# A change to a kernel

A Trainium2 kernel in raw Bass. Each change is traced through the code before it is run; then its result is given, and at the end why.

## The inputs

From the reference program:

~~~python
D_MODEL = 1024
BATCH = 1
SEQ = 512
DEPTH = 1
DEC_BATCH = 8
DEC_SEQ = 8
PAST_LEN = 1024
PAGE_SIZE = 128
C_CONV = 512
CONV_K = 31
N_HEADS = 8
N_KV = 2
HEAD_DIM = 64
HPG = N_HEADS // N_KV
CMP_BLOCK = 32
CMP_STRIDE = 16
CMP_RATIO = CMP_BLOCK // CMP_STRIDE
SEL_BLOCK = 64
N_SEL = 16
WINDOW = 512
Q_BLOCK = 128
ROPE_THETA = 10000.0
FORCE_BONUS = 1000.0
NEG_INF = -1e30
N_GROUPS = 4
EXP_PER_GROUP = 8
N_EXPERTS = N_GROUPS * EXP_PER_GROUP
TOP_K_IN_GROUP = 2
D_EXPERT = 128
EPS = 1e-6
KV_W = N_KV * HEAD_DIM
IN_SPLITS = (2 * C_CONV, N_HEADS * HEAD_DIM, KV_W, KV_W, KV_W, KV_W, KV_W, KV_W, 3 * N_HEADS, 2 * D_MODEL)
IN_COLS = sum(IN_SPLITS)
kernel_name = 'hybrid_conformer_nsa_hmoe_step'
~~~

The reference program's inputs, by name, type and shape:

~~~text
x_prompt: float32 [1, 512, 1024]
x_sample: float32 [8, 8, 1024]
cache_k_cmp: float32 [1, 80, 128, 2, 64]
cache_v_cmp: float32 [1, 80, 128, 2, 64]
cache_k_sel: float32 [1, 80, 128, 2, 64]
cache_v_sel: float32 [1, 80, 128, 2, 64]
state_k_win: float32 [1, 8, 512, 2, 64]
state_v_win: float32 [1, 8, 512, 2, 64]
state_conv: float32 [1, 8, 30, 512]
page_table: int32 [8, 8]
g_mix: float32 [1, 1024]
w_in: float32 [1, 1024, 4376]
w_dw: float32 [1, 31, 512]
b_dw: float32 [1, 512]
conv_norm_g: float32 [1, 512]
conv_norm_b: float32 [1, 512]
w_conv_out: float32 [1, 512, 1024]
w_ck1: float32 [1, 32, 64, 64]
b_ck1: float32 [1, 64]
w_ck2: float32 [1, 64, 64]
w_cv1: float32 [1, 32, 64, 64]
b_cv1: float32 [1, 64]
w_cv2: float32 [1, 64, 64]
w_nsa_out: float32 [1, 512, 1024]
w_o: float32 [1, 1024, 1024]
g_ffn: float32 [1, 1024]
w_rg: float32 [1, 1024, 4]
b_rg: float32 [1, 4]
w_re: float32 [1, 1024, 32]
b_re: float32 [1, 32]
w_gate: float32 [1, 32, 1024, 128]
w_up: float32 [1, 32, 1024, 128]
w_down: float32 [1, 32, 128, 1024]
g_final: float32 [1024]
~~~

## The kernel

This version passes the check below. Parts that the changes do not touch are left out, as marked.

~~~python
from contextlib import ExitStack
import numpy as np
import concourse.bass as bass
from concourse import mybir
F32 = mybir.dt.float32
BF16 = mybir.dt.bfloat16
I32 = mybir.dt.int32
U16 = mybir.dt.uint16
U32 = mybir.dt.uint32
ALU = mybir.AluOpType
ACT = mybir.ActivationFunctionType
AX = mybir.AxisListType
P = 128
D = 1024
KD = D // P
SEQ, DB, DS = 512, 8, 8
NS_TOK = DB * DS
T = SEQ + NS_TOK
# ... lines 19 to 25 left out
HD = 64
NKV = 2
HPG = 4
NH = NKV * HPG
PAST = 1024
PAGE = 128
NPG = PAST // PAGE
NPHYS = DB * NPG * 5 // 4
# ... lines 34 to 37 left out
NCP = (SEQ - 32) // 16 + 1
NCS = (PAST + DS - 32) // 16 + 1
STR_S = DB * PAST // 16
STR_P = SEQ // 16
STR = STR_S + STR_P
# ... lines 43 to 50 left out
KVN = MG0 - KV0
# ... lines 52 to 57 left out
ORDER += [("own", 0), ("q", 0), ("w1", 0), ("w1own", 0), ("raw", 1, 0), ("raw", 1, 1), ("q", 1), ("w2", 0), ("rope", 0),
          ("raw", 1, 2), ("raw", 1, 3), ("q", 2), ("raw", 1, 4), ("raw", 1, 5), ("rope", 1), ("raw", 1, 6), ("raw", 1, 7), ("own", 1), ("rope", 2),
          ("w1", 1), ("w1own", 1), ("q", 3), ("w2", 1), "w2own", ("rope", 3)]
# ... lines 61 to 63 left out
def pair_gates(p):
    return [27 + p] if p + 1 < DB // 2 else [27 + p, 28 + p]
for p in range(DB // 2):
    more = p + 1 < DB // 2
    ORDER += [("sel", p)] + [("turn", p - 1)] * (p > 0) + [("keys", p + 1, n) for n in (2, 0, 1)] * more + [("small", p + 1)] * more + [("mg", n) for n in pair_gates(p)]
    ORDER += [("pt", p), ("pt2", p)] + [("pcn", p + 1)] * more + [("out", p)] + [("imp", p + 1), ("head", p + 1)] * more
ORDER += [("turn", DB // 2 - 1)]
assert len(set(ORDER)) == len(ORDER)
JOB = {name: n for n, name in enumerate(ORDER)}
HOMES = {"sel": 0, "pt": 0, "small": 1, "pt2": 1, "imp": 1, "pcn": 2, "head": 2, "out": 3, "turn": 3}
PLACE, USED = [], [0] * SLOTS
for n, name in enumerate(ORDER):
# ... lines 76 to 90 left out
JOB.update({name: J_OUT + 2 * KD + n for n, name in enumerate(LATE)})
# ... lines 92 to 103 left out
def build(nc, a):
    o = a["outs"]
    with ExitStack() as ctx:
# ... lines 107 to 111 left out
        def slot(j):
            return ps[:, home_of(j)[0], :]
# ... lines 114 to 125 left out
        def claim(pe, j, it=None, per=0, after=()):
            wants = [want(x, it, per, 1) for x in after]
            if home_of(j)[1]:
                wants.append(want(j, it, per, 0))
            highest(pe, emptied, wants)
        def take(eng, *jobs, it=None, per=0):
            highest(eng, filled, [want(j, it, per, 1) for j in jobs])
        def result_of(eng, *jobs, it=None, per=0):
            highest(eng, emptied, [want(j, it, per, 1) for j in jobs])
        def fill(ins, j):
            ins.then_inc(filled[home_of(j)[0]], 1)
        def give(ins, j):
            ins.then_inc(emptied[home_of(j)[0]], 1)
        PAIRS = DB // 2
# ... lines 140 to 163 left out
        keep2 = sb("keep2", [P, CC * (PAD + SEQ) + CC * DB * (PAD + DS) + 2 * T])
# ... lines 165 to 168 left out
        gS = sb("gS", [P, DB // 2, 3])
# ... lines 170 to 184 left out
        b1 = sb("b1", [HD, 2])
        w2 = sb("w2", [HD, 2, HD])
        pidx = sb("pidx", [P, DB // 2 + 2 * DB], I32)
        gidx = sb("gidx", [P, DB // 2 + 2 * DB], I32)
# ... lines 189 to 212 left out
        vcS = cut(0, DB, P, parts=HD, base=k3)
        kcT = cut(1024, STR, base=k3)
# ... lines 215 to 218 left out
        kcB = cut(3808, 2 * STR_P, base=k3)
        vcB = cut(3872, P, parts=2 * STR_P, base=k3)
# ... lines 221 to 227 left out
        aS = cut(CC * (PAD + SEQ), CC, DB, PAD + DS, base=k2)
        kT = cut(CC * (PAD + SEQ) + CC * DB * (PAD + DS), 2, T, base=k2)
# ... lines 230 to 239 left out
        cprod = cut(9216, CC, DB, TAPS)
        XT = cut(0, NKV, KD, STR, base=mg_flat)
        raw = [cut(2048 * s, 16, P) for s in range(2)]
        w1 = cut(4096, KD, P)
        upper = cut(0, NKV, STR, parts=HD, base=oT_flat)
        pre = cut(2 * STR, NKV, STR, parts=HD, base=oT_flat)
# ... lines 246 to 252 left out
        PcT = cut(3072, 512, parts=2 * STR_P)
        Pc = [cut(3584 + 256 * s, QT * NKV, STR_P) for s in range(2)]
# ... lines 255 to 267 left out
        PW = PAST + WIN + 2 * DS + NCS
        CMP0 = PW - NCS
# ... lines 270 to 302 left out
        which_g, which = cut(8330, NT, 8, base=mg_flat).bitcast(U32), cut(8370, NT, 8, base=mg_flat).bitcast(U32)
# ... lines 304 to 354 left out
        s_upper = sem("s_upper")
# ... lines 356 to 425 left out
        N_KVOUT = 4 + 4 + 2 * DB
# ... lines 427 to 436 left out
        consts = [
            (gffn2[:, :], a["g_ffn"].rearrange("l (p k) -> (l p) k", p=P)),
            (b1[:, 0:1], a["b_ck1"].rearrange("l e -> e l")),
            (b1[:, 1:2], a["b_cv1"].rearrange("l e -> e l")),
# ... lines 441 to 451 left out
        idx_loads = [(pidx[n * 64:(n + 1) * 64, r:r + 1], pt[2 * r + n, :].unsqueeze(1).to_broadcast([NPG, 8]).unsqueeze(2)) for n in range(2) for r in range(DB // 2)]
        quad_pt = pt.rearrange("b (h p) -> p (b h)", h=2)
        idx_loads += [(pidx[n * 32:(n + 1) * 32, DB // 2:], quad_pt[n:n + 1, :].to_broadcast([32, 2 * DB])) for n in range(4)]
        ALL_CONST = 16 * len(consts)
        firsts, at = [(ident[:, :], a["c_ident"])], 0
# ... lines 457 to 493 left out
        cscores = cbank[:, 0:QT * NKV * STR_P].rearrange("p (n k) -> p n k", k=STR_P)
        cstat = [stats[:, 16 * NU + 24 * c:16 * NU + 24 * c + 24].rearrange("p (s n) -> p s n", s=3) for c in range(HPG)]
        @block.sync
        def _(sp):
# ... lines 498 to 512 left out
            def compress_weights(name):
                for r in range(2):
                    sp.dma_start(w1[:, :, r * HD:(r + 1) * HD],
# ... lines 516 to 528 left out
            take(sp, JOB["w1own", 0])
# ... lines 530 to 581 left out
            def gate_up(x, e=None):
                for n, name in enumerate(("w_gate", "w_up")):
# ... lines 584 to 641 left out
                    return
                more_of[x] = used, e = over(x)
                freed(x, 1)
                sp.nop(nofuse=True)
                with sp.If(used < NE):
                    gate_up(x, e)
                with sp.Else():
                    sp.sem_inc(s_we[x % HOMES_W], 32)
            def next_down(x):
                freed(x, 3)
                if x not in more_of:
                    down(x)
                    return
                used, e = more_of[x]
                sp.nop(nofuse=True)
                with sp.If(used < NE):
                    down(x, e)
                with sp.Else():
                    sp.sem_inc(s_wd[x % HOMES_W], 16)
            for x in range(HOMES_W, 2 * NUSUAL):
                if x == 2 * MID:
                    sp.wait_ge(s_eid, 2)
                next_gate_up(x)
                if x - 2 >= HOMES_W:
                    next_down(x - 2)
            next_down(2 * NUSUAL - 2)
            next_down(2 * NUSUAL - 1)
            more = more_blocks(sp)
            with sp.If(more < NE):
                for x in range(2 * NUSUAL, 2 * NPAIR):
                    _, e = over(x)
                    freed(x, 1)
                    gate_up(x, e)
                    freed(x, 3)
                    down(x, e)
            for s in range(2):
                sp.wait_ge(s_ye[s], 16 * ((NUSUAL + 1 - s) // 2))
            with sp.If(more < NE):
                for s in range(2):
                    sp.wait_ge(s_ye[s], 16 * ((NPAIR + 1 - s) // 2))
            for i in LAST_TILES:
                sp.dma_start(got[0][0:TS[i], i, :], a["yscratch"][i * P:i * P + TS[i], :]).then_inc(s_got[i], 16)
            for n, i in enumerate(FINALS[:-1]):
                sp.wait_ge(s_final, n + 1)
                sp.dma_start(o["y_prompt"][0, i * P:(i + 1) * P, :], h[:, i, :]).then_inc(s_out, 16)
            for n, c in enumerate(HALVES):
                sp.wait_ge(s_final, NT + n)
                sp.dma_start(o["y_sample"].rearrange("b t d -> (b t) d")[:, c], h[0:NS_TOK, QT, c]).then_inc(s_out, 16)
            sp.wait_ge(s_out, 16 * (NT + 1))
            sp.wait_ge(s_kvout, 16 * N_KVOUT)
            sp.wait_ge(s_cso, 16 * (1 + DB))
            sp.wait_ge(s_kcout, 32)
# ... lines 694 to 699 stand in the diff
            return halves(slot(j))[:, :, 0:T // 2]
        def scales_by_tile(pool, st, n):
            for i in range(NT):
                pool.wait_ge(s_sq, NT * n + i + 1)
                c = slice(i, i + 1)
                st.do(nc.gpsimd.tensor_scalar(rs[:, n, c], ss[:, n, c], 1.0 / D, EPS, ALU.mult, ALU.add))
                nc.gpsimd.tensor_tensor(rs[:, n, c], rs[:, n, c], mhalf[:, c], ALU.pow).then_inc(s_pow, 1)
        def spread(copy, how, j, u):
            for q in range(2):
                for g in range(NKV):
                    v = slot(j)[g * HD:(g + 1) * HD, :].rearrange("p (k q s) -> p k q s", q=2, s=P)[:, :, q, :]
                    k0 = (u % 2) * (KD // 2)
                    last = copy(XT[q * HD:(q + 1) * HD, g, k0:k0 + KD // 2, (u // 2) * P:(u // 2 + 1) * P], v, *how)
            return last
        def spread_own(copy, how, j):
            for q in range(2):
                for g in range(NKV):
                    v = slot(j)[g * HD:(g + 1) * HD, 0:512].rearrange("p (k q s) -> p k q s", q=2, s=STR_P)[:, :, q, :]
                    last = copy(XT[q * HD:(q + 1) * HD, g, :, STR_S:STR], v, *how)
            return last
        @block.gpsimd
        def _(pool):
            st = Steps(pool, s_pool)
            nc.gpsimd.memset(ss[:, :, :], 1.0).then_inc(s_pads, 1)
            st.do(nc.gpsimd.memset(mhalf[:, :], -0.5))
            nc.gpsimd.memset(aP[:, :, 0:PAD], 0.0).then_inc(s_pads, 1)
            nc.gpsimd.memset(pre, 0.0).then_inc(s_pads, 1)
            nc.gpsimd.memset(kcB[:, :], 0.0).then_inc(s_pads, 1)
            nc.gpsimd.memset(vcB[:, :], 0.0).then_inc(s_pads, 1)
            scales_by_tile(pool, st, 0)
            pool.wait_ge(s_const, ALL_CONST)
            for dst, src in idx_loads:
                with nc.allow_non_contiguous_dma(reason="a few words"):
                    pool.dma_start(dst, src).then_inc(s_idx, 16)
            def rope(i):
                result_of(pool, JOB["kv", i])
                r = on(h, i)
                x = kv[r, i, 2 * P:6 * P].rearrange("p (s x) -> p s x", x=2 * P)[:, :, 0:P].rearrange("p s (g h e) -> p s g h e", g=NKV, h=2)
                y = rot[r, i, :, :].rearrange("p s (g h e) -> p s g h e", g=NKV, h=2)
                full = [TS[i], 2, NKV, 32]
                for g in range(NKV):
                    co = cosR[r, i, :].unsqueeze(1).to_broadcast([TS[i], 2, 32])
                    si = sinR[r, i, :].unsqueeze(1).to_broadcast([TS[i], 2, 32])
                    t0, t1 = rtmp[r, 0, :, g, :], rtmp[r, 1, :, g, :]
                    nc.gpsimd.tensor_tensor(t0, x[:, :, g, 0, :], co, ALU.mult)
                    st.do(nc.gpsimd.tensor_tensor(t1, x[:, :, g, 1, :], si, ALU.mult))
                    st.do(nc.gpsimd.tensor_tensor(y[:, :, g, 0, :], t0, t1, ALU.subtract))
                    nc.gpsimd.tensor_tensor(t0, x[:, :, g, 1, :], co, ALU.mult)
                    st.do(nc.gpsimd.tensor_tensor(t1, x[:, :, g, 0, :], si, ALU.mult))
                    ins = nc.gpsimd.tensor_tensor(y[:, :, g, 1, :], t0, t1, ALU.add)
                    if g == 0:
                        st.do(ins)
# ... lines 752 to 756 left out
            nc.gpsimd.tensor_scalar(gidx[:, 0:DB // 2], pidx[:, 0:DB // 2], float(PAGE // 16), pmod[:, 0:1], ALU.mult, ALU.add)
            st.do(nc.gpsimd.tensor_scalar(gidx[:, DB // 2:], pidx[:, DB // 2:], float(PAGE // 4), pmod[:, 1:2], ALU.mult, ALU.add))
# ... lines 759 to 778 left out
            for b in range(DB):
# ... lines 780 to 791 left out
            for b in range(DB):
# ... lines 793 to 796 left out
            def own_strides(n):
                pool.dma_start(own_rows[n][0:STR_P, :, :], o[("k_cmp_p", "v_cmp_p")[n]][0, 0].rearrange("(s r) g d -> s r (g d)", r=16)).then_inc(s_raw[0] if n == 0 else s_own, 16)
# ... lines 799 to 804 left out
            take(pool, JOB["own", 0])
# ... lines 806 to 808 left out
            for b in range(DB):
# ... lines 810 to 816 left out
            def gather(name, dst, b, s):
                for half in range(2):
                    n = DB // 2 + 2 * b + half
                    pool.indirect_dma_start(dst[:, half * 4:(half + 1) * 4, :].rearrange("p a b -> p (a b)"), None, quads_of[name],
                                            bass.IndirectOffsetOnAxis(ap=gidx[:, n:n + 1], axis=0)).then_inc(s, 16)
            conv_done(pool)
            pool.wait_ge(s_cso, 16 * (1 + DB))
# ... lines 824 to 869 left out
            def rows_in(p):
                pool.indirect_dma_start(xe[p % 4], None, a["xscratch"][0:T, :], bass.IndirectOffsetOnAxis(ap=slots_of[:, 0, blocks_of(p):blocks_of(p) + 1], axis=0),
                                        bounds_check=T - 1, oob_is_err=False).then_inc(s_xe[p % 4], 16)
            def rows_out(p):
                result_of(pool, J_MOE + 4 * p + 2, J_MOE + 4 * p + 3)
                pool.indirect_dma_start(a["yscratch"][0:2 * T, :], bass.IndirectOffsetOnAxis(ap=slots_of[:, 1, blocks_of(p):blocks_of(p) + 1], axis=0), ye[p % 2], None,
                                        bounds_check=2 * T - 1, oob_is_err=False).then_inc(s_ye[p % 2], 16)
            def rows_of(p0, p1):
                for p in range(p0, min(p0 + 4, p1)):
                    if p >= 4:
                        take(pool, J_MOE + 4 * (p - 4))
                    rows_in(p)
                for p in range(p0, p1):
                    if p + 4 < p1:
                        take(pool, J_MOE + 4 * p)
                        rows_in(p + 4)
                    rows_out(p)
            rows_of(0, NUSUAL)
            pool.wait_ge(s_eid, 2)
            more = more_blocks(pool)
            with pool.If(more < NE):
                rows_of(NUSUAL, NPAIR)
        @block.scalar
        def _(act):
            for dst, src in firsts:
                with nc.allow_non_contiguous_dma(reason="small vectors, once"):
                    act.dma_start(dst, src).then_inc(s_first, 16)
            act.wait_ge(s_pads, 1)
            for i in range(NT):
                act.wait_ge(s_x_tile[i], 16)
                nc.scalar.activation(xs[on(xs, i), i, :], h[on(h, i), i, :], ACT.Square, accum_out=ss[on(ss, i), 0, i:i + 1]).then_inc(s_sq, 1)
            for dst, src in consts:
                with nc.allow_non_contiguous_dma(reason="small vectors, once"):
                    act.dma_start(dst, src).then_inc(s_const, 16)
            result_of(act, JOB["kv", QT - 1])
            act.dma_start(tok(o["k_cmp_p"]), kv[:, 0:QT, 0:P]).then_inc(s_kcout, 16)
            act.dma_start(tok(o["v_cmp_p"]), kv[:, 0:QT, P:2 * P]).then_inc(s_kcout, 16)
            result_of(act, JOB["kv", QT])
            for i in range(NT):
                nc.scalar.activation(gates[on(kv, i), i, :], kv[on(kv, i), i, 6 * P:KVN], ACT.Sigmoid).then_inc(s_gates, 1)
            def gate_sigmoid(c):
                j = JOB["gs", c]
                take(act, j)
                if c >= 2:
                    result_of(act, JOB["ga", c - 2])
                give(nc.scalar.activation(halves(sg[c % 2]), tokens(j), ACT.Sigmoid), j)
            def spread_raw(n, *us):
                for u in us:
                    j = JOB["raw", n, u]
                    take(act, j)
                    give(spread(nc.scalar.activation, (ACT.Copy,), j, u), j)
            def spread_raw_own(n):
                j = JOB["own", n]
# ... lines 923 to 934 stand in the diff
            def queries(c):
                j = JOB["q", c]
                take(act, j)
                nc.scalar.activation(halves(qT[:, c, :]), tokens(j), ACT.Copy, scale=HD ** -0.5)
                give(nc.scalar.activation(qs[:, 0, c, :], tokens(j)[:, 1, T // 2 - NS_TOK:], ACT.Copy, scale=HD ** -0.5), j)
            gate_sigmoid(0)
            spread_raw(0, 0)
            gate_sigmoid(1)
            spread_raw(0, 1, 2)
            gate_sigmoid(2)
            spread_raw(0, 3, 4)
            gate_sigmoid(3)
            spread_raw(0, 5, 6, 7)
            j = JOB["cso"]
            take(act, j)
            nc.scalar.activation(cso[0:PAD, 0, :], slot(j)[0:PAD, 0:C], ACT.Copy)
            give(nc.scalar.activation(cso[0:NS_TOK, 1, :], slot(j)[0:NS_TOK, C:2 * C], ACT.Copy), j)
            spread_raw_own(0)
            queries(0)
            upper_halves(0)
            compress_silu(0)
            spread_raw(1, 0, 1)
            queries(1)
            spread_raw(1, 2, 3)
            queries(2)
            spread_raw(1, 5, 7)
            upper_halves(1)
            compress_silu(1)
            queries(3)
            j = JOB["w2", 1]
            take(act, j)
            give(nc.scalar.activation(vcS[:, :, :].rearrange("p b n -> p (b n)"), slot(j)[0:HD, :], ACT.Copy), j)
            def merge_gate(n, src):
                half = T // 2
                return nc.scalar.activation(mgT[:, n // 2, (n % 2) * half:(n % 2 + 1) * half], src[:, 0:half], ACT.Sigmoid)
            def merge_gates(*ns):
                for n in ns:
                    j = JOB["mg", n]
                    take(act, j)
                    give(merge_gate(n, slot(j)), j)
            def exps(u):
                x = unit[u]
                act.wait_ge(s_max, u + 1)
                if u >= 3:
                    for g in range(NKV):
                        act.wait_ge(s_turned[g], u - 2)
                for g in range(NKV):
                    for b in range(x.n_br):
                        k = slice(b * x.nk, (b + 1) * x.nk)
                        nc.scalar.activation(x.prob[:, g, k], x.scores[:, g, k], ACT.Exp, bias=x.stat(0)[:, g, b:b + 1],
                                             accum_out=x.stat(1)[:, g, b:b + 1]).then_inc(s_exp, 1)
            def cmp_exps(c):
                act.wait_ge(s_cless, c + 1)
                nc.scalar.activation(Pc[c % 2], Pc[c % 2], ACT.Exp).then_inc(s_cexp, 1)
            def cmp_turned(c):
# ... lines 990 to 992 left out
                nc.scalar.activation(PcT, cbank[0:2 * STR_P, :], ACT.Copy).then_inc(s_cpt, 1)
            def probs_turned(u):
# ... lines 995 to 998 left out
                nc.scalar.activation(x.prob_t[:, 1, 0:x.width], turned[1][:, 0:x.width], ACT.Copy).then_inc(s_pt[1], 1)
            def heads_out(c):
                act.wait_ge(s_pv, (c + 1) * PER_C)
                nc.scalar.activation(oT[:, c, 0:SEQ], obank, ACT.Copy).then_inc(s_oT, 1)
# ... lines 1003 to 1016 left out
            def keys_turned(pair, n):
                j = JOB["keys", pair, n]
                take(act, j)
                give(nc.scalar.activation(ksT[0] if n == 0 else kwT.rearrange("p b n -> p (b n)"), slot(j), ACT.Copy), j)
            def new_keys(pair, lo, hi, bias, total):
                return nc.scalar.activation(Ps[pair % 2][:, CMP0 - 2 * DS + lo:CMP0 - 2 * DS + hi], snew[pair % 2][:, lo:hi], ACT.Exp,
                                            bias=sv[pair % 2][:, bias:bias + 1], accum_out=sv[pair % 2][:, total:total + 1])
            def small_exps(pair):
# ... lines 1025 to 1027 left out
                nc.scalar.activation(Ps[pair % 2][:, CMP0:PW], slot(j)[:, 528:528 + NCS], ACT.Exp, bias=v[:, 0:1], accum_out=v[:, 24:25]).then_inc(s_expc, 1)
                give(nc.scalar.activation(Ps[pair % 2][:, PAST:PAST + WIN], slot(j)[:, 0:WIN], ACT.Exp, bias=v[:, 3:4], accum_out=v[:, 11:12]), j)
                new_keys(pair, DS, 2 * DS, 3, 12)
            def cmp_turned(pair):
                j = JOB["pcn", pair]
                take(act, j)
                give(nc.scalar.activation(pcT[0:NCS, :], slot(j)[0:NCS, 0:P], ACT.Copy), j)
# ... lines 1035 to 1038 left out
            give(nc.scalar.activation(halves(rstd), tokens(j), ACT.Copy), j)
# ... lines 1040 to 1049 left out
            give(nc.scalar.activation(halves(rstd), tokens(j), ACT.Copy), j)
# ... lines 1051 to 1062 left out
            def turned_out(pair):
# ... lines 1064 to 1066 left out
                for g in range(NKV):
                    r = slice(g * HD, (g + 1) * HD)
                    src = slot(j)[r, 0:P].rearrange("p (b x) -> p b x", b=2)[:, :, g * 32:(g + 1) * 32].rearrange("p b (c t) -> p b c t", t=DS)
                    last = nc.scalar.activation(oT[r, :, at:at + 2 * DS].rearrange("p c (b t) -> p b c t", t=DS), src, ACT.Copy)
                give(last, j)
            def sample_pair(pair):
# ... lines 1073 to 1089 left out
                nc.scalar.activation(PTs[:, 8:12, :].rearrange("p a b -> p (a b)"), slot(j)[:, 0:512], ACT.Copy)
                nc.scalar.activation(PTn[0:DS, 0:2, :].rearrange("p a b -> p (a b)"), slot(j)[0:DS, 512:768], ACT.Copy)
                give(nc.scalar.activation(PTn[0:NCS, 2, :], slot(j)[0:NCS, 768:896], ACT.Copy), j)
# ... lines 1093 to 1100 left out
            nc.scalar.activation(codes[:, :, 1, :], in_block, ACT.Copy, scale=q_id).then_inc(s_onehot, 1)
# ... lines 1102 to 1111 left out
            def results(p):
# ... lines 1113 to 1115 left out
                for half in range(2):
                    take(act, j + 2 + half)
                    give(nc.scalar.activation(ye[p % 2][:, half * 512:(half + 1) * 512], slot(j + 2 + half)[:, 0:512], ACT.Copy), j + 2 + half)
# ... lines 1119 to 1135 left out
            for n, i in enumerate(FINALS):
# ... lines 1137 to 1145 left out
        def _(dve):
# ... lines 1147 to 1160 left out
            def keys_values(i):
# ... lines 1162 to 1165 left out
                else:
                    half = KVN // 2
                    V.tensor_copy(kv[0:NS_TOK, i, 0:half], slot(j)[0:NS_TOK, 0:half])
                    give(V.tensor_copy(kv[0:NS_TOK, i, half:], slot(j)[NS_TOK:P, 512:512 + half]), j)
# ... lines 1170 to 1175 left out
            row_scaled(4)
            keys_values(0)
            row_turned(2)
            row_turned(3)
            keys_values(1)
            row_turned(4)
            for i in (2, 3, 4):
                keys_values(i)
            def gated(c):
                j = JOB["ga", c]
                take(dve, j)
                result_of(dve, JOB["gs", c])
                half = T // 2
                V.tensor_tensor(aP[:, c, PAD:PAD + half], tokens(j)[:, 0, :], sg[c % 2][:, 0:half], ALU.mult)
                V.tensor_tensor(aP[:, c, PAD + half:], tokens(j)[:, 1, 0:SEQ - half], sg[c % 2][:, half:SEQ], ALU.mult)
                give(V.tensor_tensor(anew[:, c, :], tokens(j)[:, 1, SEQ - half:], sg[c % 2][:, SEQ:T], ALU.mult), j)
            def keys_turned(s):
                j = JOB["kt", s]
                take(dve, j)
                give(V.tensor_copy(kT[:, s, :], slot(j)[:, 0:T]), j)
            def tap(c, k):
                if k == 0:
                    result_of(dve, JOB["ga", c])
                    V.tensor_scalar(cv[:, c, 0:SEQ], aP[:, c, 0:SEQ], wdw[:, c, 0:1], bdw[:, c:c + 1], ALU.mult, ALU.add).then_inc(s_tap[c], 1)
                else:
                    dve.wait_ge(s_tap[c], k)
                    V.scalar_tensor_tensor(cv[:, c, 0:SEQ], aP[:, c, k:k + SEQ], wdw[:, c, k:k + 1], cv[:, c, 0:SEQ], ALU.mult, ALU.add).then_inc(s_tap[c], 1)
            def conv(c, k0, k1):
                for k in range(k0, k1):
                    tap(c, k)
            def conv_two(c, k, c2, k2, n):
                for i in range(n):
                    tap(c, k + i)
                    tap(c2, k2 + i)
            def spread_raw(n, u):
                j = JOB["raw", n, u]
                take(dve, j)
                give(spread(V.tensor_copy, (), j, u), j)
            def conv_sample(t0, t1):
                if t0 == 0:
                    dve.wait_ge(s_anew, CC)
                    result_of(dve, JOB["ga", CC - 2], JOB["ga", CC - 1])
                weights = wdw[:, :, :].unsqueeze(2).to_broadcast([P, CC, DB, TAPS])
                new = cv[:, :, SEQ:T].rearrange("p c (b t) -> p c b t", t=DS)
                for t in range(t0, t1):
                    if t:
                        dve.wait_ge(s_prod, 2 * t)
                    V.tensor_tensor(cprod, aS[:, :, :, t:t + TAPS], weights, ALU.mult).then_inc(s_prod, 1)
                    dve.wait_ge(s_prod, 2 * t + 1)
                    V.tensor_reduce(new[:, :, :, t], cprod, AX.X, ALU.add).then_inc(s_prod, 1)
                if t1 == DS:
                    dve.wait_ge(s_prod, 2 * DS)
# ... lines 1228 to 1249 stand in the diff
                st.do(V.tensor_tensor(qtmp[:, 1, :], qT[:, c, :], cosT[:, :], ALU.mult))
                take(dve, j)
                give(V.tensor_tensor(halves(qtmp[:, 0, :]), tokens(j), halves(sinT[:, :]), ALU.mult), j)
                result_of(dve, j)
                V.tensor_tensor(qrot[:, c, :], qtmp[:, 0, 0:SEQ], qtmp[:, 1, 0:SEQ], ALU.add).then_inc(s_qrot, 1)
                st.do(V.tensor_tensor(qs[:, 1, c, :], qtmp[:, 0, SEQ:T], qtmp[:, 1, SEQ:T], ALU.add))
            j = JOB["cst"]
            take(dve, j)
            for c in range(CC):
                at = (c // 2) * 512 + (c % 2) * 240
                last = V.tensor_copy(aS[:, c, :, 0:PAD], slot(j)[:, at:at + DB * PAD].rearrange("p (b k) -> p b k", k=PAD))
            give(last, j)
            j = JOB["wdw"]
            take(dve, j)
            give(V.tensor_copy(wdw[:, :, :].rearrange("p c k -> p (c k)"), slot(j)[:, 0:CC * TAPS]), j)
            dve.wait_ge(s_const, ALL_CONST)
            dve.wait_ge(s_gates, NT)
            gc = gates[:, 0, :].rearrange("p (h r) -> p h r", r=3)[:, :, 0]
            V.tensor_scalar(gc, gc, anyok[:, 0:1], None, ALU.mult).then_inc(s_anyok, 1)
            dve.wait_ge(s_pads, 2)
            result_of(dve, JOB["cst"], JOB["wdw"])
            gated(0)
            keys_turned(0)
            conv(0, 0, 20)
            gated(1)
            keys_turned(1)
            conv_two(0, 20, 1, 0, 11)
            gated(2)
            conv_two(1, 11, 2, 0, 11)
            gated(3)
            conv_two(1, 22, 2, 11, 9)
            conv_two(2, 20, 3, 0, 9)
            compress_pre(0)
            conv_two(2, 29, 3, 9, 2)
            conv(3, 11, 22)
            j = JOB["w2", 0]
            take(dve, j)
            dve.wait_ge(s_pads, 5)
            for g in range(NKV):
                r = slice(g * HD, (g + 1) * HD)
                V.tensor_copy(kcB[r, g * STR_P:(g + 1) * STR_P], slot(j)[r, STR_S:STR])
            give(V.tensor_copy(kcT[:, :], slot(j)[:, 0:STR]), j)
            rotated(0)
            conv(3, 22, TAPS)
            spread_raw(1, 4)
            rotated(1)
            spread_raw(1, 6)
            j = JOB["own", 1]
            take(dve, j)
            give(spread_own(V.tensor_copy, (), j), j)
            rotated(2)
            conv_sample(0, 5)
# ... lines 1302 to 1305 left out
            for g in range(NKV):
                r = slice(g * STR_P, (g + 1) * STR_P)
# ... lines 1308 to 1329 left out
            wide_c = lambda v: v.unsqueeze(2).to_broadcast([P, QT * NKV, STR_P])
# ... lines 1331 to 1362 left out
            def small_maxima(pair):
                j, v = JOB["small", pair], sv[pair % 2]
                take(dve, j)
                V.tensor_reduce(v[:, 0:1], slot(j)[:, 528:528 + NCS], AX.X, ALU.max, negate=True)
# ... lines 1367 to 1370 left out
            def cmp_scaled(pair):
# ... lines 1372 to 1374 left out
                V.tensor_scalar(pcn[:, 0:NCS], Ps[pair % 2][:, CMP0:PW], v[:, 20:21], None, ALU.mult).then_inc(s_pcn, 1)
# ... lines 1376 to 1389 left out
            def selected_maxima(pair):
                j, x, v = JOB["sel", pair], imp[pair % 2], sv[pair % 2]
                take(dve, j)
                for hf in range(2):
                    sl = slot(j)[:, hf * 512:(hf + 1) * 512].rearrange("p (r b n) -> p r b n", r=4, n=16)
                    dropped = x[:, 4, hf * 8:(hf + 1) * 8].unsqueeze(1).unsqueeze(3).to_broadcast([P, 4, 8, 16])
                    ins = V.tensor_tensor(sl, sl, dropped, ALU.add)
# ... lines 1397 to 1400 left out
            def scaled(pair):
# ... lines 1402 to 1406 left out
                dve.wait_ge(s_gs, 16 * DB)
                st.do(V.tensor_tensor(v[:, 32:35], v[:, 28:31], gS[:, pair, :], ALU.mult))
                for lo, hi, c in ((0, PAST, 1), (PAST, PAST + WIN, 2), (CMP0 - 2 * DS, CMP0 - DS, 1), (CMP0 - DS, CMP0, 2), (CMP0, PW, 0)):
                    V.tensor_scalar(x[:, lo:hi], x[:, lo:hi], v[:, 32 + c:33 + c], None, ALU.mult).then_inc(s_scaled, 1)
# ... lines 1411 to 1462 left out
            for m in range(KD):
# ... lines 1464 to 1467 left out
                give(V.tensor_tensor(halves(mt[:, 0, :]), tokens(j), halves(mgT[:, m, :]), ALU.mult), j)
                take(dve, j2)
                give(V.tensor_tensor(halves(mt[:, 1, :]), tokens(j2), halves(mgT[:, KD + m, :]), ALU.mult), j2)
# ... lines 1471 to 1610 left out
            for n, i in enumerate(ON_PE):
# ... lines 1612 to 1662 left out
        def _(pe):
            mm = nc.tensor.matmul
            tr = nc.tensor.transpose
            def project(j, weights, x, n_k):
                claim(pe, j)
                for b in range(2):
                    for k in range(n_k):
                        last = mm(tokens(j)[:, b, :], weights(k), halves(x[:, k, :])[:, b, :], start=k == 0, stop=k == n_k - 1)
                fill(last, j)
            pe.wait_ge(s_first, 16 * len(firsts))
            j = JOB["vecs"]
            fill(tr(slot(j)[:, 0:N_VEC], vec_rows[:, :], ident[0:N_VEC, 0:N_VEC]), j)
            def row_turned(i):
                j, n = JOB["norm", i], TS[i]
                pe.wait_ge(s_xs, i + 1)
                claim(pe, j)
                for k in range(KD):
                    last = tr(slot(j)[:, k * P:k * P + n], xs[0:n, i, k * P:(k + 1) * P], ident[0:n, 0:n])
                fill(last, j)
            def keys_values(i):
                j = JOB["kv", i]
                result_of(pe, JOB["norm", i])
                claim(pe, j)
                if i < QT:
                    for lo, hi in ((0, 512), (512, KVN)):
                        for k in range(KD):
                            if i == 0 and lo == 0 and k % 2 == 0:
                                pe.wait_ge(s_wkv[k // 2], 16)
                            last = mm(slot(j)[:, lo:hi], xT[:, k, i * P:(i + 1) * P], wkv[:, k, lo:hi], start=k == 0, stop=k == KD - 1)
                else:
                    half = KVN // 2
                    for k in range(KD):
                        for b in range(2):
                            last = mm(slot(j)[b * NS_TOK:(b + 1) * NS_TOK, b * 512:b * 512 + half], xT[:, k, SEQ:T], wkv[:, k, b * half:(b + 1) * half],
                                      start=k == 0, stop=k == KD - 1)
                fill(last, j)
            row_turned(0)
            row_turned(1)
            keys_values(0)
            row_turned(2)
            row_turned(3)
            keys_values(1)
            row_turned(4)
            for i in (2, 3, 4):
                keys_values(i)
            j = JOB["cst"]
            pe.wait_ge(s_cst, 32)
            claim(pe, j)
            for c in range(CC):
                for half in range(2):
                    at = (c // 2) * 512 + (c % 2) * 240 + half * 120
                    last = tr(slot(j)[:, at:at + 120], cst[0:120, half, c * P:(c + 1) * P], ident[0:120, 0:120])
            fill(last, j)
            j = JOB["wdw"]
            claim(pe, j)
            for c in range(CC):
                last = tr(slot(j)[:, c * TAPS:(c + 1) * TAPS], wdr[:, c * P:(c + 1) * P], ident[0:TAPS, 0:TAPS])
            fill(last, j)
            def glu(name, c):
                n = 2 * c + ("gs", "ga").index(name)
                pe.wait_ge(s_wring[n % 4], 16 * (n // 4 + 1))
                project(JOB[name, c], lambda k: wring[n % 4][:, k, :], xT, KD)
            def keys_turned(s):
                j = JOB["kt", s]
                claim(pe, j)
                pe.wait_ge(s_rope, NT)
                for i in range(NT):
                    last = tr(slot(j)[:, i * P:i * P + TS[i]], rot[on(h, i), i, s, :], ident[on(h, i), on(h, i)])
                fill(last, j)
            def raw_turned(n, *us):
                for u in us:
                    r = u // 2
                    j = JOB["raw", n, u]
                    if u % 2 == 0:
                        pe.wait_ge(s_raw[r % 2], 16 * (r // 2 + 1) + (48 if r % 2 == 0 else 32) * n)
                    claim(pe, j)
                    for k in range(KD):
                        last = tr(slot(j)[:, k * P:(k + 1) * P], raw[r % 2][:, (u % 2) * KD + k, :], ident[:, :])
                    fill(last, j)
            def own_turned(n):
                j = JOB["own", n]
                src = (raw[0], raw_own)[n]
                pe.wait_ge(*((s_raw[0], 48) if n == 0 else (s_own, 16)))
                claim(pe, j)
                for k in range(16):
# ... lines 1748 to 1767 stand in the diff
            def rotated(c):
                j = JOB["rope", c]
                result_of(pe, JOB["q", c])
                claim(pe, j)
                for b in range(2):
                    last = mm(tokens(j)[:, b, :], perm[:, :], halves(qT[:, c, :])[:, b, :], start=True, stop=True)
                fill(last, j)
            glu("gs", 0)
            glu("ga", 0)
            raw_turned(0, 0)
            keys_turned(0)
            glu("gs", 1)
            raw_turned(0, 1)
            glu("ga", 1)
            raw_turned(0, 2)
            keys_turned(1)
            glu("gs", 2)
            raw_turned(0, 3)
            glu("ga", 2)
            raw_turned(0, 4)
            glu("gs", 3)
            raw_turned(0, 5)
            glu("ga", 3)
            raw_turned(0, 6, 7)
            j = JOB["cso"]
            claim(pe, j)
            for c in range(CC):
                result_of(pe, JOB["ga", c])
            for c in range(CC):
                tr(slot(j)[0:PAD, c * P:(c + 1) * P], aP[:, c, SEQ:SEQ + PAD], ident[:, :])
                last = tr(slot(j)[0:NS_TOK, C + c * P:C + (c + 1) * P], anew[:, c, :], ident[:, :])
            fill(last, j)
            own_turned(0)
            pe.wait_ge(s_const, ALL_CONST)
            queries(0)
            compress_first(0)
            raw_turned(1, 0, 1)
            queries(1)
            j = JOB["w2", 0]
            pe.wait_ge(s_silu, 1)
            claim(pe, j)
            for g in range(NKV):
                r = slice(g * HD, (g + 1) * HD)
                mm(slot(j)[r, 0:512], w2[:, 0, :], upper[:, g, 0:512], start=True, stop=True)
                last = mm(slot(j)[r, 512:STR], w2[:, 0, :], upper[:, g, 512:STR], start=True, stop=True)
            fill(last, j)
            rotated(0)
            raw_turned(1, 2, 3)
            queries(2)
            raw_turned(1, 4, 5)
            rotated(1)
            raw_turned(1, 6, 7)
# ... lines 1820 to 1825 left out
            claim(pe, j)
            for b in range(DB):
                for g in range(NKV):
                    last = mm(slot(j)[0:HD, b * P + g * HD:b * P + (g + 1) * HD], upper[:, g, b * HD:(b + 1) * HD], w2[:, 1, :], start=True, stop=True)
            fill(last, j)
            j = JOB["w2own"]
            claim(pe, j)
            for g in range(NKV):
                last = mm(slot(j)[g * STR_P:(g + 1) * STR_P, g * HD:(g + 1) * HD], upper[:, g, STR_S:STR], w2[:, 1, :], start=True, stop=True)
            fill(last, j)
# ... lines 1836 to 1839 left out
            def merge_gate(n, out, k0=0, k1=KD):
                half = T // 2
                if k0 == 0 and n % 2 == 0:
                    pe.wait_ge(s_wmg[n // 2 % 3], 16 * (n // 6 + 1))
                for k in range(k0, k1):
                    last = mm(out[:, 0:half], wmg[n // 2 % 3][:, k, :], xT[:, k, (n % 2) * half:(n % 2 + 1) * half], start=k == 0, stop=k == KD - 1, skip_group_check=True)
                return last
            def merge_gates(*ns):
                for n in ns:
                    j = JOB["mg", n]
                    claim(pe, j)
                    fill(merge_gate(n, slot(j)), j)
            def scores(u):
# ... lines 1853 to 1857 left out
                for b, br in enumerate(x.brs):
# ... lines 1859 to 1886 left out
            def cmp_scores(c):
                if c:
                    pe.wait_ge(s_cpt, c)
                for qt in range(QT):
                    at = cbank[:, qt * NKV * STR_P:(qt + 1) * NKV * STR_P]
                    mm(at, qT[:, c, qt * P:(qt + 1) * P], kcB[:, :], start=True, stop=False, skip_group_check=True)
                    for g in range(NKV):
                        last = mm(at[:, g * STR_P:(g + 1) * STR_P], identb[:, :], cmask[:, qt, :], start=False, stop=True, skip_group_check=True)
                last.then_inc(s_cscore, 1)
            def cmp_turns(c):
                pe.wait_ge(s_cnorm, c + 1)
                for qt in range(QT):
                    last = tr(cbank[0:2 * STR_P, qt * P:(qt + 1) * P], Pc[c % 2][:, qt * NKV:(qt + 1) * NKV, :].rearrange("p g k -> p (g k)"), ident[:, :])
# ... lines 1900 to 1927 left out
            def keys(pair, *ns):
                for n in ns:
                    j = JOB["keys", pair, n]
                    pe.wait_ge(*((s_kin[n], 32 * (pair + 1)) if n < 2 else (s_kw, 32 * (pair + 1))))
                    claim(pe, j)
# ... lines 1933 to 1935 left out
                    fill(last, j)
            def over_channels(j, x):
                claim(pe, j)
                for b in range(2):
                    for c in range(CC):
                        last = mm(tokens(j)[:, b, :], onesC[:, :], halves(x[:, c, :])[:, b, :], start=c == 0, stop=c == CC - 1)
                fill(last, j)
            def small_scores(pair):
# ... lines 1944 to 1946 left out
                claim(pe, j)
# ... lines 1948 to 1955 left out
                for b in range(2):
                    last = mm(S[b * 64:b * 64 + 64, 528:528 + NCS], y[:, 0, b, :], z[:, b, 2 * DS:2 * DS + NCS], start=True, stop=True, skip_group_check=True)
                fill(last, j)
            def cmp_turned(pair):
                j = JOB["pcn", pair]
                pe.wait_ge(s_pcn, pair + 1)
                claim(pe, j)
                fill(tr(slot(j)[:, 0:P], pcn, ident[:, :]), j)
            def importance(pair):
                j = JOB["imp", pair]
                result_of(pe, JOB["pcn", pair])
                claim(pe, j)
                fill(mm(slot(j)[:, 0:NSELB], pcT[0:NCS, :], ovl[0:NCS, :], start=True, stop=True), j)
            def over_heads(pair):
                j = JOB["head", pair]
                result_of(pe, JOB["imp", pair])
                claim(pe, j)
                fill(mm(slot(j)[:, 0:NSELB], hsum[:, :], imp[pair % 2][:, 0, :], start=True, stop=True), j)
            def outputs_turned(pair):
                j = JOB["turn", pair]
                result_of(pe, JOB["out", pair])
                claim(pe, j)
                fill(tr(slot(j)[:, 0:P], osb, ident[:, :]), j)
            def sample_pair(pair):
# ... lines 1980 to 1982 left out
                claim(pe, j)
# ... lines 1984 to 1986 left out
                fill(last, j)
# ... lines 1988 to 1995 left out
                claim(pe, j)
                for n in range(8):
                    last = tr(slot(j)[:, n * P:(n + 1) * P], x[:, n * P:(n + 1) * P], ident[:, :])
                fill(last, j)
                j = JOB["pt2", pair]
                claim(pe, j)
# ... lines 2002 to 2005 left out
                fill(tr(slot(j)[0:NCS, 768:896], x[:, CMP0:PW], ident[:, :]), j)
# ... lines 2007 to 2014 left out
                claim(pe, j)
# ... lines 2016 to 2029 left out
                for b in range(2):
                    last = mm(O[b], PTn[0:NCS, 2, rows_b[b]], vst[0:NCS, b, 2, :], start=False, stop=True, skip_group_check=True)
                fill(last, j)
# ... lines 2033 to 2073 left out
            def merged_out(i):
                j = JOB["wo", i]
                claim(pe, j)
                if i < QT:
                    for lo in (0, 512):
                        for k in range(KD):
                            if i == 0 and lo == 0:
                                pe.wait_ge(s_merged, k + 1)
                            last = mm(slot(j)[:, lo:lo + 512], xT[:, k, i * P:(i + 1) * P], wo[:, k, lo:lo + 512], start=k == 0, stop=k == KD - 1)
# ... lines 2083 to 2087 left out
                fill(last, j)
            def normed_turned(i):
                j, n = JOB["n2", i], TS[i]
                pe.wait_ge(s_xs, NT + i + 1)
                claim(pe, j)
                for k in range(KD):
                    last = tr(slot(j)[:, k * P:k * P + n], xs2[0:n, i, k * P:(k + 1) * P], ident[0:n, 0:n])
                fill(last, j)
            def logits(i):
# ... lines 2097 to 2099 left out
                claim(pe, j)
                for k in range(KD):
                    last = mm(slot(j)[0:n, 0:NR], xT[:, k, i * P:i * P + n], wr[:, k, :], start=k == 0, stop=k == KD - 1)
                fill(last, j)
            def busy(j, n):
                claim(pe, j)
# ... lines 2106 to 2127 left out
            fill(mm(at[:, 512:512 + NE], ones_b, so_far[:, NT * NE:], start=True, stop=True), J_POS)
            busy(J_INV, 42)
            pe.wait_ge(s_onehot, 3)
            for x in range(2 * NT):
                r = on(h, x % NT)
                for half in range(2):
                    last = mm(slot(J_INV)[half * BR:(half + 1) * BR, 0:2 * NPAIR].rearrange("p (c a) -> p c a", c=2), in_row[r, x, :],
                              codes[r, x, :, :].rearrange("p c (a b) -> p c a b", b=2)[:, :, :, half], start=x == 0, stop=x == 2 * NT - 1)
            fill(last, J_INV)
            def turn(p):
                j = J_MOE + 4 * p
                pe.wait_ge(s_xe[p % 4], 16 * (p // 4 + 1))
                claim(pe, j)
                for k in range(KD):
                    last = tr(slot(j)[:, k * P:(k + 1) * P], xe[p % 4].rearrange("c (p k) -> c p k", k=KD)[:, :, k], ident[:, :])
                fill(last, j)
            def gates_ups(p):
                j = J_MOE + 4 * p
                claim(pe, j + 1, after=(j,))
# ... lines 2147 to 2152 left out
                fill(last, j + 1)
# ... lines 2154 to 2156 left out
            def downs(p):
                j = J_MOE + 4 * p
                for half in range(2):
                    claim(pe, j + 2 + half, after=(j + 1,) if half == 0 else ())
                    if half == 0:
                        for x in (2 * p, 2 * p + 1):
                            pe.wait_ge(s_wd[x % HOMES_W], 16 * (x // HOMES_W + 1))
                    for u in range(2):
                        last = mm(slot(j + 2 + half)[u * BR:(u + 1) * BR, 0:512], hidT[p % 2][:, u * BR:(u + 1) * BR],
                                  wdn[(2 * p + u) % HOMES_W][:, half * 512:(half + 1) * 512], start=True, stop=True)
                    fill(last, j + 2 + half)
# ... lines 2168 to 2196 left out
            for n, i in enumerate(ON_PE):
# ... lines 2198 to 2205 left out
KVP, KVS = (1, 1, SEQ, NKV, HD), (1, DB, DS, NKV, HD)
OUTS = [("y_prompt", (1, SEQ, D)), ("y_sample", (DB, DS, D)),
        ("k_cmp_p", KVP), ("v_cmp_p", KVP), ("k_sel_p", KVP), ("v_sel_p", KVP), ("k_win_p", KVP), ("v_win_p", KVP), ("conv_p", (1, 1, PAD, C)),
        ("k_cmp_s", KVS), ("v_cmp_s", KVS), ("k_sel_s", KVS), ("v_sel_s", KVS),
        ("k_win_s", (1, DB, WIN, NKV, HD)), ("v_win_s", (1, DB, WIN, NKV, HD)), ("conv_s", (1, DB, PAD, C))]
def constants():
# ... lines 2212 to 2214 left out
    pos = np.concatenate([np.arange(SEQ), np.tile(PAST + np.arange(DS), DB)]).astype(f)
# ... lines 2216 to 2269 left out
~~~

## The check

Each version is built for the chip and then run in the instruction-level simulator with its race detector on. The run must end, and the outputs must be finite and agree with the reference within bounds. A version can fail by a data race, a semaphore race, a deadlock, NaN or inf, wrong values, a read of memory that it has not written, or a refusal by the build. The simulator fills memory that was never written with NaN and refuses most reads of bytes that still belong to an earlier tile.

## Change 1, to the kernel above

~~~diff
--- before.py
+++ after.py
@@ -694,6 +694,8 @@
             sp.wait_ge(s_moved, 16 * 3)
         def on(t, i):
             return slice(0, TS[i])
+        def first_job(n, g):
+            return JOB[("w1", "w1own")[g], n]
         def halves(x):
             return x.rearrange("p (b n) -> p b n", b=2)
         def tokens(j):
@@ -923,12 +925,11 @@
                 take(act, j)
                 give(spread_own(nc.scalar.activation, (ACT.Copy,), j), j)
             def upper_halves(n):
-                j = JOB["w1", n]
-                take(act, j)
-                nc.scalar.activation(upper[:, :, 0:STR_S], slot(j)[HD:P, :].rearrange("p (g n) -> p g n", g=NKV), ACT.Copy).then_inc(s_upper, 1)
-                j = JOB["w1own", n]
-                take(act, j)
-                nc.scalar.activation(upper[:, :, STR_S:STR], slot(j)[HD:P, 0:2 * STR_P].rearrange("p (g n) -> p g n", g=NKV), ACT.Copy).then_inc(s_upper, 1)
+                for g in range(NKV):
+                    j = first_job(n, g)
+                    take(act, j)
+                    nc.scalar.activation(upper[:, g, 0:STR_S].rearrange("p (b n) -> p b n", b=2), halves(slot(j))[HD:P, :, 0:STR_S // 2], ACT.Copy)
+                    nc.scalar.activation(upper[:, g, STR_S:STR], halves(slot(j))[HD:P, 1, STR_S // 2:STR_S // 2 + STR_P], ACT.Copy).then_inc(s_upper, 1)
             def compress_silu(n):
                 result_of(act, JOB["w1", n], JOB["w1own", n])
                 nc.scalar.activation(upper, pre, ACT.Silu).then_inc(s_silu, 1)
@@ -1228,22 +1229,18 @@
                     for c in range(CC):
                         V.tensor_scalar(cv[:, c, SEQ:T], cv[:, c, SEQ:T], bdw[:, c:c + 1], None, ALU.add).then_inc(s_conv, 1)
             def compress_pre(n):
-                j = JOB["w1", n]
                 dve.wait_ge(s_pads, 3)
-                take(dve, j)
-                dve.wait_ge(s_upper, 2 * n + 1)
+                by_block = lambda x: x[:, 0:STR_S].rearrange("p (h b n) -> p h b n", h=2, b=DB // 2)
                 for g in range(NKV):
-                    lo = slot(j)[0:HD, g * 512:(g + 1) * 512].rearrange("p (b n) -> p b n", b=DB)
-                    last = V.scalar_tensor_tensor(pre[:, g, 0:STR_S].rearrange("p (b n) -> p b n", b=DB)[:, :, 0:NCS], lo[:, :, 0:NCS], b1[:, n:n + 1],
-                                                  upper[:, g, 0:STR_S].rearrange("p (b n) -> p b n", b=DB)[:, :, 1:NCS + 1], ALU.add, ALU.add)
-                give(last, j)
-                j = JOB["w1own", n]
-                take(dve, j)
-                dve.wait_ge(s_upper, 2 * n + 2)
-                for g in range(NKV):
-                    last = V.scalar_tensor_tensor(pre[:, g, STR_S:STR_S + NCP], slot(j)[0:HD, g * STR_P:g * STR_P + NCP], b1[:, n:n + 1],
-                                                  upper[:, g, STR_S + 1:STR_S + 1 + NCP], ALU.add, ALU.add)
-                give(last, j)
+                    j = first_job(n, g)
+                    take(dve, j)
+                    dve.wait_ge(s_upper, 2 * n + g + 1)
+                    lo = halves(slot(j))[0:HD, :, 0:STR_S // 2].rearrange("p h (b n) -> p h b n", b=DB // 2)
+                    V.scalar_tensor_tensor(by_block(pre[:, g, :])[:, :, :, 0:NCS], lo[:, :, :, 0:NCS], b1[:, n:n + 1],
+                                           by_block(upper[:, g, :])[:, :, :, 1:NCS + 1], ALU.add, ALU.add)
+                    own = halves(slot(j))[0:HD, 1, STR_S // 2:STR_S // 2 + NCP]
+                    give(V.scalar_tensor_tensor(pre[:, g, STR_S:STR_S + NCP], own, b1[:, n:n + 1],
+                                                upper[:, g, STR_S + 1:STR_S + 1 + NCP], ALU.add, ALU.add), j)
             def rotated(c):
                 j = JOB["rope", c]
                 result_of(dve, JOB["q", c])
@@ -1748,20 +1745,15 @@
                     last = tr(slot(j)[:, k * STR_P:(k + 1) * STR_P], src[0:STR_P, k, :], ident[0:STR_P, 0:STR_P])
                 fill(last, j)
             def compress_first(n):
-                j = JOB["w1", n]
                 pe.wait_ge(s_w1, 32 * (n + 1))
                 result_of(pe, *[JOB["raw", n, u] for u in range(4, DB)], JOB["own", n])
-                claim(pe, j)
                 for g in range(NKV):
-                    for k in range(KD):
-                        last = mm(slot(j)[:, g * 512:(g + 1) * 512], w1[:, k, :], XT[:, g, k, 0:STR_S], start=k == 0, stop=k == KD - 1)
-                fill(last, j)
-                j = JOB["w1own", n]
-                claim(pe, j)
-                for g in range(NKV):
-                    for k in range(KD):
-                        last = mm(slot(j)[:, g * STR_P:(g + 1) * STR_P], w1[:, k, :], XT[:, g, k, STR_S:STR], start=k == 0, stop=k == KD - 1)
-                fill(last, j)
+                    j = first_job(n, g)
+                    claim(pe, j)
+                    for half, (lo, hi) in enumerate(((0, STR_S // 2), (STR_S // 2, STR))):
+                        for k in range(KD):
+                            last = mm(halves(slot(j))[:, half, 0:hi - lo], w1[:, k, :], XT[:, g, k, lo:hi], start=k == 0, stop=k == KD - 1)
+                    fill(last, j)
             def queries(c):
                 pe.wait_ge(s_wq[c], 32)
                 project(JOB["q", c], lambda k: wq[c][:, k, :], xT, KD)
~~~

### Trace

1. The diff, hunk by hunk.
- Helper `first_job(n, g)`: maps g = 0 to job `w1`, g = 1 to job `w1own`.
- ACT `upper_halves`: one job per g. Two copies from PSUM partitions 64..127 into `upper[:, g, ...]`, and one `s_upper` increment per g.
- DVE `compress_pre`: per g, `take`, wait `s_upper`, two `scalar_tensor_tensor` into `pre`, then `give`. The large one now has shape [64, 2, 4, 63].
- PE `compress_first`: per g, claim one slot, write strides 0..255 into its first half and 256..543 into its second.

2. Sizes. `STR_S = 8*1024//16 = 512`, `STR_P = 32`, `STR = 544`, `NCS = 1000//16+1 = 63`, `NCP = 480//16+1 = 31`. A slot spans 1024 fp32, which `halves` makes [128, 2, 512], so two 2 KiB banks. Do the matmul outputs fit? Half 0 takes 256 columns and half 1 takes 544-256 = 288. Both stay below 512 and inside one bank, and the moving operand `XT[:, g, k, lo:hi]` has matching widths.

3. Accumulation flags. For each half, `start=k == 0, stop=k == KD - 1` runs k = 0..7. The half 0 group closes in its bank before half 1 opens in the other. A first matmul clears written-bits only for its own bank and quadrants, as the Trainium skill's PSUM page says, so neither half disturbs the other.

4. Slot counts. `ORDER` has `("w1", 0), ("w1own", 0)` adjacent. PE claims and fills `w1` then `w1own`, once each, as before. ACT takes both in that order, and DVE gives each once. With g = 0, is anything needed from g = 1 before `give(w1)`? ACT's g = 0 copies require only `take(w1)`, and DVE needs `s_upper` at 2n+1. If the homes were equal, claiming `w1own` would wait for a give that can happen. No cycle appears.

5. Semaphore `s_upper`. Increments are 1, 2 for n = 0 and 3, 4 for n = 1. The waits `2 * n + g + 1` are 1, 2, 3, 4. The first ACT copy of each pair has no increment. The skill's PSUM page says the ScalarE queue is strict FIFO, and the second copy carries the increment on the engine instruction, so its completion covers the earlier copy. ACT is the only incrementer printed.

6. PSUM collisions. ACT reads both banks of the `w1` slot, then increments; DVE reads that slot only after the increment. ACT next touches the `w1own` slot, and DVE reaches it only at value 2n+2. PE's writes are before `fill`. The same bank is never open to two engines.

7. Reuse of `upper` and `pre`. `compress_silu(0)` uses `result_of(act, JOB["w1", n], JOB["w1own", n])`. Each give sits on the second DVE operation of its g, after both reads of `upper`. At n = 1, ACT's first write to `upper` follows `take(w1, 1)`, whose PE fill comes after the `w2` matmuls that read `upper`. DVE's first write to `pre` follows `s_upper >= 3`, which ACT posts after its Silu of n = 0. The hazard closes with real waits.

8. `XT` and `w1` reuse. `raw` jobs of n = 1 are filled by PE after `compress_first(0)`, so spreads into `XT` follow its reads. The SP line `take(sp, JOB["w1own", 0])` now waits for the g = 1 fill, the last PE read of `w1`. PE matmuls complete in order, so g = 0 is covered too.

9. Values. Column c of half 1 is stride 256+c. ACT copies [64, 2, 256] into strides 0..511, and columns 256..287 of half 1 into 512..543. DVE's block view has n = 64 with indices 0..62 against `upper` 1..63. The own view is columns 256..286 against `upper` 513..543, 31 on each side. First, middle and last block agree: block 4 begins at half 1, column 0, which is stride 256. The prior zero fill of `pre` stays behind `dve.wait_ge(s_pads, 3)`. Values are right.

10. Operand legality. ACT: input steps are (512, 2), (1, 256), two free dims. DVE: what patterns does `V.scalar_tensor_tensor(by_block(pre[:, g, :])[:, :, :, 0:NCS], lo[:, :, :, 0:NCS], ...)` carry? Output and `upper` have (256, 2), (64, 4), (1, 63); the first two merge to (64, 8). `lo` has (512, 2), (64, 4), (1, 63). Since 4*64 = 256 is not 512, it cannot merge and has three free dims. The old line had (64, 8), (1, 63), only two.

11. Is a three-free-dim pattern available to this instruction? The passing `V.tensor_tensor(cprod, aS[...], weights, ALU.mult)` carries (31, 4), (0, 8), (1, 31), so `tensor_tensor` has three. The skill's DVE operand page names that layout `s3s3d3_tt`, three 3-D patterns, and says it has no immediate. `scalar_tensor_tensor` must additionally carry a scalar, here the pointer `b1[:, n:n + 1]`, and a second op in a 64-byte instruction. A layout already too full for an immediate with three 3-D patterns leaves no evident place for it, which points to two-dim patterns for this form. Every printed passing use, `tap` and the old `compress_pre`, has at most two free dims. The Trainium skill does not state this form's limit directly, so this is an inference from instruction size.

12. Weighing. Semaphores, slots, banks, reuse and indices all close. The one exposed access is `lo` with its unmergeable bank step of 512 across three free dims. If the form holds only two, refusal comes at the build, before any run. The forecast is a build refusal, with real uncertainty because the limit is inferred.

Verdict before the run: the build refuses it (chance of passing: 40 in 100).

### Result

The version was refused by the build.

~~~text
AssertionError: scalar_tensor_tensor: in0 lowers to [[4096, 64], [512, 2], [64, 4], [1, 63]], which has 3 free dimensions of more than one element; the compiler back end takes at most two besides the partition dimension (contiguous dimensions merge: slice or rearrange the operand so that they do, or issue one scalar_tensor_tensor per outer index) (the compiler back end: "ScalarTensorTensor instruction requires 2D or 3D inputs")
  line 2259, in kernel: build(nc, args)
  line 1146, in build: @block.vector
  line 1279, in _: compress_pre(0)
  line 1239, in compress_pre: V.scalar_tensor_tensor(by_block(pre[:, g, :])[:, :, :, 0:NCS], lo[:, :, :, 0:NCS], b1[:, n:n + 1],
~~~

## Trying a fix

Steps 10 to 12 found this fault. The message's in0 is `lo`: `[512, 2]` and `[64, 4]` cannot merge, leaving three free dimensions where `scalar_tensor_tensor` takes two. The repair issues one instruction per half, so every operand keeps `[64, 4], [1, 63]`.

~~~diff
--- before.py
+++ after.py
@@ -1231,12 +1231,14 @@
             def compress_pre(n):
                 dve.wait_ge(s_pads, 3)
-                by_block = lambda x: x[:, 0:STR_S].rearrange("p (h b n) -> p h b n", h=2, b=DB // 2)
+                by_block = lambda x: x.rearrange("p (b n) -> p b n", b=DB // 2)
                 for g in range(NKV):
                     j = first_job(n, g)
                     take(dve, j)
                     dve.wait_ge(s_upper, 2 * n + g + 1)
-                    lo = halves(slot(j))[0:HD, :, 0:STR_S // 2].rearrange("p h (b n) -> p h b n", b=DB // 2)
-                    V.scalar_tensor_tensor(by_block(pre[:, g, :])[:, :, :, 0:NCS], lo[:, :, :, 0:NCS], b1[:, n:n + 1],
-                                           by_block(upper[:, g, :])[:, :, :, 1:NCS + 1], ALU.add, ALU.add)
+                    for half in range(2):
+                        at = slice(half * (STR_S // 2), (half + 1) * (STR_S // 2))
+                        lo = by_block(halves(slot(j))[0:HD, half, 0:STR_S // 2])
+                        V.scalar_tensor_tensor(by_block(pre[:, g, at])[:, :, 0:NCS], lo[:, :, 0:NCS], b1[:, n:n + 1],
+                                               by_block(upper[:, g, at])[:, :, 1:NCS + 1], ALU.add, ALU.add)
                     own = halves(slot(j))[0:HD, 1, STR_S // 2:STR_S // 2 + NCP]
                     give(V.scalar_tensor_tensor(pre[:, g, STR_S:STR_S + NCP], own, b1[:, n:n + 1],
~~~

Both halves now have two free dimensions in `pre`, `lo` and `upper`, while the own-stride operation already has one. The two writes cover strides 0 to 255 and 256 to 511, without overlap. The `give` stays on the last DVE operation, so slot and `s_upper` counts are unchanged. ACT's copies have only two free dimensions. The remaining risk is a race or left-out use of the slots that the build refusal hid. Chance of passing: 88 in 100.

The patched version passed the check.

The pass confirms that the three `scalar_tensor_tensor` per g, one per half and one for the own strides, build and give right values; the patched version was not run on a chip. The patch cures the fault for the check and keeps the change's layout, adding one DVE instruction per g. "every operand keeps" is too wide: `pre` and `upper` merged to `[64, 8]` before, and `b1[:, n:n + 1]` is one column. ACT's own-stride copy has one free dimension, not two.

## Why change 1 failed

The message gives the rule: this instruction form takes at most two free dimensions of more than one element, counted after contiguous ones merge. Before the change each g held its 512 sample strides in consecutive columns, `slot(j)[0:HD, g * 512:(g + 1) * 512]`, so `b=DB` gave one uniform block step across all eight blocks and two free dimensions in every tensor operand.

On a chip. The build refuses this version, so no program exists and nothing reaches a chip.

The trace in hindsight. The forecast was right. Steps 10 and 12 decided it and hold. Step 11 only inferred the two-dimension limit from `s3s3d3_tt` and the instruction's size; the message settles the limit, though not that reason for it.

Step 7, for n = 1, rests on PE calling `compress_first(1)` after the `w2` matmuls of n = 0. The call is in left-out lines, but the PE lines from `compress_first(0)` through those matmuls are printed without a gap and do not hold it. Step 5 lets the increment on the second ACT copy cover the first. The refused version never ran; the patched version ran with the same ACT and PE lines and the check raised nothing against them.

To carry over. When a change alters the layout or the view of an operand, as splitting a PSUM result over two banks does, write out each operand's [step, count] list after merging and compare it with what that instruction form takes; `scalar_tensor_tensor` takes at most two free dimensions of more than one element, even where `tensor_tensor` in the same kernel carries three.
